# A change to a kernel

A Trainium2 kernel in raw Bass. Each change is traced through the code before it is run; then its result is given, and at the end why.

## The inputs

From the reference program:

~~~python
D_MODEL = 1024
BATCH = 1
SEQ = 256
DEPTH = 1
GRID_W = 64
CTX_LEN = 256
RMS_EPS = 1e-6
N_MOD = 6
NA_HEADS = 8
NA_HEAD_DIM = 64
NA_WIDTH = NA_HEADS * NA_HEAD_DIM
WIN_ROWS = 8
WIN_COLS = 16
NA_QCB = 16
NA_KCB = 32
HG_HEADS = 4
HG_DK = 128
HG_DV = 128
HG_KEY_WIDTH = HG_HEADS * HG_DK
HG_WIDTH = HG_HEADS * HG_DV
HG_CHUNK = 64
GQA_Q_HEADS = 8
GQA_KV_HEADS = 2
GQA_HEAD_DIM = 64
GQA_Q_WIDTH = GQA_Q_HEADS * GQA_HEAD_DIM
GQA_KV_WIDTH = GQA_KV_HEADS * GQA_HEAD_DIM
GQA_BLOCK = 128
ROPE_THETA = 10000.0
N_BRANCHES = 3
BRANCH_W = 512
N_GROUPS = 4
EXPERTS_PER_GROUP = 4
N_EXPERTS = N_GROUPS * EXPERTS_PER_GROUP
TOP_K = 2
EXPERT_HIDDEN = 512
IN_SPLITS = (NA_WIDTH, NA_WIDTH, NA_WIDTH,
             HG_KEY_WIDTH, HG_KEY_WIDTH, HG_KEY_WIDTH, HG_WIDTH, HG_WIDTH,
             GQA_Q_WIDTH, GQA_KV_WIDTH, GQA_KV_WIDTH,
             D_MODEL, D_MODEL, D_MODEL)
kernel_name = 'hybrid_na_hgrn2_gqa_hmoe_dit'
_drawn_inputs = setup_inputs
def setup_inputs(seed: int = 0) -> dict:
    key = jax.random.key(seed)
    ks = iter(jax.random.split(key, 32))
    d = D_MODEL
    def nrm(shape, s):
        return jax.random.normal(next(ks), shape, jnp.float32) * s
    return {
        'x': nrm((BATCH, SEQ, d), 1.0),
        'c': nrm((BATCH, d), 1.0),
        'ctx': nrm((BATCH, CTX_LEN, d), 1.0),
        'c_ctx': nrm((d,), 1.0),
        'w_ada': nrm((DEPTH, d, N_MOD * d), 0.5 * d ** -0.5),
        'b_ada': nrm((DEPTH, N_MOD * d), 0.02),
        'g_mix': 1.0 + nrm((DEPTH, d), 0.1),
        'g_ffn': 1.0 + nrm((DEPTH, d), 0.1),
        'w_in': nrm((DEPTH, d, IN_COLS), d ** -0.5),
        'na_rpb': nrm((DEPTH, NA_HEADS, 2 * WIN_ROWS - 1, 2 * WIN_COLS - 1), 0.1),
        'hg_lb_logits': nrm((DEPTH, 2, HG_KEY_WIDTH), 1.0),
        'hg_norm_g': 1.0 + nrm((DEPTH, HG_DV), 0.1),
        'gqa_qnorm_g': 1.0 + nrm((DEPTH, GQA_HEAD_DIM), 0.1),
        'gqa_knorm_g': 1.0 + nrm((DEPTH, GQA_HEAD_DIM), 0.1),
        'w_branch': nrm((DEPTH, N_BRANCHES, BRANCH_W, d), BRANCH_W ** -0.5),
        'w_out': nrm((DEPTH, d, d), d ** -0.5),
        'w_group_router': nrm((DEPTH, d, N_GROUPS), d ** -0.5),
        'b_group_router': nrm((DEPTH, N_GROUPS), 0.01),
        'w_expert_router': nrm((DEPTH, d, N_EXPERTS), d ** -0.5),
        'b_expert_router': nrm((DEPTH, N_EXPERTS), 0.01),
        'w_exp_gate': nrm((DEPTH, N_EXPERTS, d, EXPERT_HIDDEN), d ** -0.5),
        'w_exp_up': nrm((DEPTH, N_EXPERTS, d, EXPERT_HIDDEN), d ** -0.5),
        'w_exp_down': nrm((DEPTH, N_EXPERTS, EXPERT_HIDDEN, d), EXPERT_HIDDEN ** -0.5),
        'g_final': 1.0 + nrm((d,), 0.1),
    }
def setup_inputs(seed=0):
    import zlib
    import numpy as np
    out = dict(_drawn_inputs(seed))
    spreads = {}
    factors = {'b_ada': 3.642,
     'g_mix': 2.972,
     'na_rpb': 8.0,
     'hg_norm_g': 4.031,
     'gqa_qnorm_g': 8.0,
     'gqa_knorm_g': 8.0,
     'b_group_router': 53.874,
     'b_expert_router': 64.0,
     'g_ffn': 4.481}
    for name, (base, spread) in spreads.items():
        noise = np.random.default_rng([zlib.crc32(name.encode()), seed]).standard_normal(out[name].shape)
        drawn = base * np.exp(spread * noise) if base else spread * noise
        out[name] = jnp.asarray(drawn.astype(out[name].dtype))
    for name, factor in factors.items():
        out[name] = (out[name] * factor).astype(out[name].dtype)
    return out
~~~

## The kernel

This version passes the check below. Parts that the changes do not touch are left out, as marked.

~~~python
import numpy as np
import concourse.bass as bass
from concourse import mybir
from concourse.alu_op_type import AluOpType as ALU
from contextlib import ExitStack
F32 = mybir.dt.float32
I32 = mybir.dt.int32
I8 = mybir.dt.int8
ACT = mybir.ActivationFunctionType
AX = mybir.AxisListType
P = 128
D = 1024
KD = D // P
L = 256
# ... lines 15 to 40 left out
SLOT = 4096
RING = (3, 4, 5, 6, 7, 0, 9, 8, 1, 2, 10)
PASS_SLOTS = ((3, 4), (5, 6), (1, 2))
LAST = PAIRS - 1
STORED = LAST * P
HALVES = 6 * PAIRS
SLOT_OF = [n % FSLOTS for n in range(len(FRONT))]
USES = [len([n for n in range(1, len(FRONT)) if SLOT_OF[n] == s]) for s in range(FSLOTS)]
MIXES = 4
MIX_K = KD // MIXES
def taken(n):
    return n + 1
def earlier(n):
    return [m for m in range(n) if SLOT_OF[m] == SLOT_OF[n]]
def group_fills(name):
    if name in ("ff", "fb", "hi", "nk", "nv"):
        n = 4
    elif name[:2] in ("br",):
        n = 4
    else:
        n = 2
    return [(name, i, "dve" if name[:2] in ("br", "ou") else "act") for i in range(n)]
# ... lines 63 to 69 stand in the diff
LOOP_SUMS = 6
PARTS = 4
PART_K = KD // PARTS
PARTS_AFTER = ("hq", "hg", "hi", "nk", "nq", "nv", "gq", "gkv")
def fill_no(name, i=0):
    return [f[:2] for f in FILLS].index((name, i))
def emptied(n):
    who = FILLS[n][2]
    return who, sum(f[2] == who for f in FILLS[:n + 1])
UNITS = [(k, t, c) for k in ("na", "gq") for t in range(NT) for c in range(4)]
STEPS = len(UNITS)
FILLER = [n for n in range(fill_no("gq"), fill_no("br0"))]
FILLER_AT = {i: [] for i in range(STEPS)}
for _i, _n in enumerate(FILLER):
    FILLER_AT[_i * STEPS // len(FILLER)].append(_n)
G_STEP = [i for i in range(STEPS) if fill_no("gkv", 1) in FILLER_AT[i]][0]
GATE_FILLS = fill_no("gate5", 1)
LEVELS = 8
SHARED = [("mix", g) for g in range(MIXES)] + [("kc", i) for i in range(4)]
# ... lines 89 to 99 left out
def build(nc, d):
    ctx = ExitStack()
    with ctx:
        TOTAL = 56327
        sb = ctx.enter_context(nc.sbuf_tensor("sb", [P, TOTAL], F32))
        banks = [ctx.enter_context(nc.psum_tensor(f"bank{i}", [P, 512], F32)) for i in range(8)]
# ... lines 106 to 108 left out
        pv_bank = banks[7]
        route_bank = (banks[7], banks[6])
        def at(start, *dims):
            n = int(np.prod(dims))
            v = sb[:, start:start + n]
            if len(dims) == 2:
                v = v.rearrange("p (a b) -> p a b", b=dims[1])
            if len(dims) == 3:
                v = v.rearrange("p (a b c) -> p a b c", b=dims[1], c=dims[2])
            return v
        slot = [at(i * SLOT, SLOT) for i in range(9)]
        A0 = FSLOTS * SLOT
# ... lines 121 to 124 left out
        Y = at(A0 + 7168, 8, L)
        X = at(A0 + 9216, 8, L)
        HALF = HGH * L
        probs = at(A0 + 7168, 2, 512)
        probsT = at(A0 + 8192, 2, 512)
        ada_mix = [at(o, KD, 512) for o in (A0, A0 + SLOT, A0 + 2 * SLOT)]
        gkv = at(A0 + 11264, 4, 256)
        B0 = A0 + 3 * SLOT
        hT = at(B0, KD, 2 * L)
        F0 = B0 + 4096
        T_lat = at(F0, 8, L)
        forget = at(F0, 2, 8, L)
        ada_mix.append(at(F0, KD, 512))
        sq = at(F0 + SLOT, KD, 512)
        F_ctx = at(F0 + 2048, 8, L)
        Kc = at(F0 + 4096, 8, L)
        kcn = at(F0 + 6144, 8, L)
        gates = at(F0 + 2048, 3 * KD, L)
        o_sb, o_tmp = at(F0, 4, L), at(F0 + 1024, 4, L)
# ... lines 144 to 149 stand in the diff
        x_nat = at(C0 + 2048, NT, D)
        ada_rows = at(C0 + 2048, 2, 512)
        AT = at(C0 + 4096, 4, 512)
        k_both = at(C0 + 6144, HGH, L)
        k_level = at(A0 + 11264, HGH, L)
        yT = at(C0 + 4096, KD, L)
        g_sq = at(C0 + 4096, 1536)
        g_rot = at(C0 + 5632, NT, 512)
        k_rot = at(C0 + 6656, NT, 128)
        h_sb = at(C0, KD, P)
        g_last = at(C0 + 4096, D)
        he = at(C0 + 5120, EH)
        sl = at(C0 + 5632, EH)
        heT = at(C0 + 6656, KH, P)
        y_sb = at(C0 + 7168, D)
        S0 = at(C0 + 7168, 8, P)
        row2 = at(C0 + 7168, D)
        bT = at(C0 + 8192, 4, L)
        na_q = at(C0 + 9216, 4, L)
        aT = na_q
        slot.append(at(C0 + 8192, SLOT))
# ... lines 171 to 175 left out
        normed, xg, sq_out = at(0, NT, D), at(2048, NT, 512), (at(3072, 1024), slot[9][:, 2048:3072])
        y_back = at(7 * SLOT, 2 * NT, D)
        acc = at(C0 + 8192, NT, D)
# ... lines 179 to 187 left out
        def sm(name):
            o, dims = SM[name]
            return small[:, o:o + int(np.prod(dims))] if len(dims) == 1 else at(E0 + o, *dims)
        ident, ones, slots_iota = sm("ident"), sm("ones"), sm("iota")
        qcos, qsin = keep(128, NT, HD), keep(128, NT, HD)
        kcos, ksin = keep(128, NT, HD), keep(128, NT, HD)
        keep(SLOT // 2 - 6 * NT * HD)
        tail_half = at(E0 + SM["cos"][0], SLOT // 2)
# ... lines 196 to 200 left out
        warm = keep(1)
# ... lines 202 to 206 left out
        ones_now = at(C0 + 768, P)
# ... lines 208 to 222 left out
        spare = keep(NT * D, NT, D)
# ... lines 224 to 226 left out
        ada_sum = {g: at(F0 + 4096 + 512 * i, 512) for i, g in enumerate(ROW_GROUPS)}
# ... lines 228 to 233 left out
        token_rows = ctx.enter_context(nc.sbuf_tensor("token_rows", [P, LAST], I32))
        token_of = keep(NT * NE, NT, NE)
        masks = ctx.enter_context(nc.sbuf_tensor("masks", [P, LEVELS - 1, P], I8))
        passes = ctx.enter_context(nc.sbuf_tensor("passes", [1, 1], I32))
        def sem(name):
            return ctx.enter_context(nc.semaphore(name))
        x_in = [sem(f"x_in{i}") for i in range(4)]
        mix_in, ff_in = [sem(f"mix_in{i}") for i in range(MIXES)], [sem(f"ff_in{i}") for i in range(4)]
        first_in = sem("first_small_in")
        mix_ready, mix_out = sem("mix_ready"), sem("mix_out")
        sq_by = {"act": sem("sq_by_act"), "dve": sem("sq_by_dve")}
        c_in, small_in, bias_in, masks_in, xnat_in, glast_in = [sem(n) for n in (
            "c_in", "small_in", "bias_in", "masks_in", "xnat_in", "glast_in")]
        w_in_ = [sem(f"weights_in{i}") for i in range(SLOTS)]
        w_used = sem("weights_used")
        ada_in, ada_part_used, ada_summed = [sem("ada_in0"), sem("ada_in1")], sem("ada_part_used"), sem("ada_summed")
        fill_ready = sem("fill_ready")
        out_by = {"act": sem("fill_out_act"), "dve": sem("fill_out_dve")}
        shared_ready, shared_out = sem("shared_ready"), sem("shared_out")
# ... lines 253 to 258 stand in the diff
        xy_ready, k_level_ready = sem("xy_ready"), sem("k_level_ready")
        o_sq, o_rec, b_ready = sem("o_sq"), sem("o_rec"), sem("b_ready")
        g_sum, g_root, g_rec, gqa_ready = sem("g_sum"), sem("g_root"), sem("g_rec"), sem("gqa_ready")
        g_tab = sem("g_tab")
        scores_ready, max_ready, exp_ready = sem("scores_ready"), sem("max_ready"), sem("exp_ready")
        norm_ready, pv_ready, pv_out = sem("norm_ready"), sem("pv_ready"), sem("pv_out")
        sig_gates = sem("sig_gates")
        brow_in, row5_in = sem("brow_in"), sem("row5_in")
        row5_ready, row5_out = sem("row5_ready"), sem("row5_out")
        x1_ready, x1_sum, x1_root, xn_ready = sem("x1_ready"), sem("x1_sum"), sem("x1_root"), sem("xn_ready")
        x1_bias_ready, x1_rec = sem("x1_bias_ready"), sem("x1_rec")
        xT_ready = sem("xT_ready")
        xT_out = {"act": sem("xT_out_act"), "dve": sem("xT_out_dve")}
        shift_ready, shift_sum, const_ready = sem("shift_ready"), sem("shift_sum"), sem("const_ready")
        router_ready, gexp_in, gexp_out = sem("router_ready"), sem("gexp_in"), sem("gexp_out")
        member_ready, pos_ready, passes_ready = sem("member_ready"), sem("pos_ready"), sem("passes_ready")
        choice_ready = sem("choice_ready")
        token_of_ready, token_sum, token_rows_ready = sem("token_of_ready"), sem("token_sum"), sem("token_rows_ready")
        rows_cleared = sem("rows_cleared")
# ... lines 278 to 308 left out
        @block.sync
        def _(sp):
            def load(s, row):
                sp.dma_start(slot[s], d["expert_w"][bass.ds(row, 1), :, :].rearrange("a p n -> p (a n)")
                             if not isinstance(row, int) else d["expert_w"][row, :, :]).then_inc(w_in_[s], 16)
            def load_half(q, e, blocks=range(4)):
                n, kind, h = q // 6, q // 2 % 3, q % 2
                s = RING[q % len(RING)]
                a, b = 512 * blocks[0], 512 * (blocks[-1] + 1)
                sp.dma_start(half[s][e][:, a:b], d["expert_w"][6 * n + 3 * e + kind, :, 2048 * h + a:2048 * h + b])\
                  .then_inc(w_in_[s], 16)
            def wait_half_used(q):
                n, kind, h = q // 6, q // 2 % 3, q % 2
                if kind == 2:
                    sp.wait_ge(down_ready, 2 * n + h + 1)
                elif h == 0:
                    sp.wait_ge(half_used, 2 * n + kind + 1)
                else:
                    sp.wait_ge((gate_ready, up_ready)[kind], n + 1)
# ... lines 328 to 337 stand in the diff
                    sp.dma_start(small[:, SMALL_FIRST:SMALL], d["small_w"][:, SMALL_FIRST:SMALL]).then_inc(small_in, 16)
            sp.dma_start(masks[:, :, :], d["level_masks"]).then_inc(masks_in, 16)
            for n, name in enumerate(FRONT):
                if name == "ff":
                    continue
                if earlier(n):
                    sp.wait_ge(w_used, taken(earlier(n)[-1]))
                if name == "gate5":
                    sp.wait_ge(pv_out, 2)
                    load_both(0)
                    load_half(1, 0)
                    sp.wait_ge(shared_out, shared_no("ada", POOLED[LOOP_SUMS - 1]) + 1)
                    load_half(4, 0)
                    sp.wait_ge(gqa_ready, 1)
                    load_half(10, 1)
                cols = SLOT // 2 if name == "gkv" else SLOT
                s = SLOT_OF[n]
                sp.dma_start(slot[s][:, 0:cols], d["front_w"][n, :, 0:cols]).then_inc(w_in_[s], 16)
                if name == "hq":
                    sp.wait_ge(ones_set, 1)
                    for q in range(2 * NT):
                        sp.dma_start(d["y_rows"][q * P:q * P + P, :].rearrange("p (a b) -> p a b", b=256),
                                     zeros.unsqueeze(1).broadcast_to([P, 4, 256])).then_inc(rows_cleared, 16)
# ... lines 361 to 419 left out
        def _(pool):
            steps = [0]
            def link(ins):
                steps[0] += 1
                ins.then_inc(p_step, 1)
                pool.wait_ge(p_step, steps[0])
            pool.wait_ge(small_in, 16)
            for c_, s_, g in ((qcos, qsin, "gqn"), (kcos, ksin, "gkn")):
                gn = sm(g).unsqueeze(1).broadcast_to([P, NT, HD])
                gs = sm(g + "_swapped").unsqueeze(1).broadcast_to([P, NT, HD])
                pool.tensor_tensor(c_, sm("cos"), gn, ALU.mult)
                last = pool.tensor_tensor(s_, sm("sin"), gs, ALU.mult)
            last.then_inc(g_tab, 1)
            pool.wait_ge(c_ready, 1)
            for q in range(PARTS * len(POOLED)):
# ... lines 435 to 441 left out
                link(pool.tensor_tensor(w, w, cvec[:, k0:k0 + PART_K, 0:1].broadcast_to([P, PART_K, 512]), ALU.mult))
# ... lines 443 to 453 left out
            rq = g_ms[:, 0:16].unsqueeze(2).broadcast_to([P, 16, HD])
            rk = g_ms[:, 16:24].rearrange("p (a b) -> p a b", b=2).unsqueeze(3).broadcast_to([P, 4, 2, HD])
# ... lines 456 to 459 left out
            for x, rot, c_, s_, nh in ((gq, g_rot, qcos, qsin, NH), (gkv, k_rot, kcos, ksin, 2)):
                for t in range(NT):
# ... lines 462 to 464 left out
                    for f in range(2):
                        ins = pool.tensor_tensor(rv[:, :, :, f, :], xv[:, :, :, 1 - f, :],
                                                 sv[:, :, f, :].unsqueeze(1).broadcast_to([P, nh, 2, 16]), ALU.mult)
                    link(ins)
                    xh = x[:, t, 0:nh * HD].rearrange("p (h c) -> p h c", c=HD)
                    link(pool.tensor_tensor(xh, xh, c_[:, t, :].unsqueeze(1).broadcast_to([P, nh, HD]), ALU.mult))
                    link(pool.tensor_tensor(x[:, t, 0:nh * HD], x[:, t, 0:nh * HD], rot[:, t, :], ALU.add))
            kx = gkv[:, NT:4, 0:128].rearrange("p t (h c) -> p t h c", c=HD)
            gk = sm("gkn").unsqueeze(1).unsqueeze(1).broadcast_to([P, 2, 2, HD])
            pool.tensor_tensor(kx, kx, gk, ALU.mult).then_inc(gqa_ready, 1)
            pool.wait_ge(rows_cleared, 16 * 2 * NT)
            for n in range(LAST):
                pool.wait_ge(token_rows_ready, 2 * n + 2)
                pool.wait_ge(y_out, 2 * n + 2)
                pool.indirect_dma_start(d["y_rows"][:, :], bass.IndirectOffsetOnAxis(token_rows[:, n:n + 1], 0), y_sb, None,
                                        bounds_check=2 * L - 1, oob_is_err=False).then_inc(y_stored, 16)
            pool.wait_ge(up_ready, LAST)
            pool.wait_ge(y_stored, 16 * LAST)
            for q in range(2 * NT):
                pool.dma_start(y_back[:, q, :], d["y_rows"][q * P:q * P + P, :]).then_inc(y_in[q], 16)
            pool.nop()
        @block.scalar
# ... lines 487 to 507 stand in the diff
                name, i, who = FILLS[n]
                assert who == "act"
                ps = banks[BANK_OF[n]]
                act.wait_ge(fill_ready, n + 1)
                two = ps[:, :].rearrange("p (a b) -> p a b", a=2)
                done = out_by["act"]
                if name in ("ff", "fb"):
                    act.activation(forget[:, :, 4 * (name == "fb") + i, :], two, ACT.Sigmoid).then_inc(done, 1)
                elif name in ("hq", "hg"):
                    raw, sig = (QR, sig_q) if name == "hq" else (bT, sig_g)
                    act.activation(raw[:, 2 * i:2 * i + 2, :], two, ACT.Copy)
                    act.activation(sig[:, 2 * i:2 * i + 2, :], two, ACT.Sigmoid).then_inc(done, 1)
                elif name == "hi":
                    act.activation(v_hg[:, i, :], ps[:, :], ACT.Copy).then_inc(done, 1)
                elif name == "nk":
                    act.activation(na_k[:, i, :], ps[:, :], ACT.Copy).then_inc(done, 1)
                elif name == "nq":
                    act.activation(na_q[:, 2 * i:2 * i + 2, :], two, ACT.Copy, scale=QSCALE).then_inc(done, 1)
                elif name == "nv":
                    if i == 0:
                        act.wait_ge(silu_hg, 2)
                    act.activation(na_v[:, i, :], ps[:, :], ACT.Copy).then_inc(done, 1)
                elif name == "gq":
                    act.activation(gq[:, i, :], ps[:, :], ACT.Copy).then_inc(done, 1)
                elif name == "gkv":
                    act.activation(gkv[:, 2 * i:2 * i + 2, :], two, ACT.Copy).then_inc(done, 1)
                elif name[:4] == "gate":
# ... lines 535 to 537 left out
                    act.activation(gates[:, c:c + 2, :], two, ACT.Copy).then_inc(done, 1)
            def level_keys(v):
# ... lines 540 to 542 left out
                act.activation(dst, two_halves(A0 + 7168, 3 * HALF, m, HALF), ACT.Copy).then_inc(k_level_ready, 1)
# ... lines 544 to 553 left out
            act.activation(o_tmp, o_sb, ACT.Square).then_inc(o_sq, 1)
            fill(fill_no("nv", 3))
            for i in range(2):
                act.wait_ge(shared_ready, shared_no("osq", i) + 1)
                act.activation(o_tmp[:, 2 * i:2 * i + 2, :],
                               shared[shared_no("osq", i) % 2][:, :].rearrange("p (a b) -> p a b", a=2),
                               ACT.Sqrt, bias=sm("eps"), scale=1.0 / P).then_inc(shared_out, 1)
            for i in range(STEPS):
                for e in range(2):
# ... lines 563 to 565 left out
                    act.activation(probs[:, e, :], score[e][:, :], ACT.Exp, bias=nmax[:, 2 * i + e:2 * i + e + 1],
# ... lines 567 to 569 left out
                if i == G_STEP:
                    act.wait_ge(g_sum, 1)
                    act.activation(g_ms, g_ms, ACT.Sqrt, bias=sm("eps"), scale=1.0 / HD).then_inc(g_root, 1)
# ... lines 573 to 576 left out
            act.activation(stat[:, 4:5], sm("eps"), ACT.Sqrt)
            for t in range(NT):
                for i in range(2):
                    u = 2 * t + i
                    cols = slice(512 * i, 512 * i + 512)
                    if u == 3:
                        act.wait_ge(xT_ready, 3)
                        act.activation(xT[1][0].rearrange("p a b -> p (a b)"), shared[0][:, :], ACT.Copy)\
                           .then_inc(xT_out["act"], 1)
                    act.wait_ge(x1_ready, u + 1)
                    act.activation(spare[:, t, cols], x_nat[:, t, cols], ACT.Square, accum_out=x1_part[:, u:u + 1])\
                       .then_inc(x1_sum, 1)
                    act.wait_ge(x1_sum, u + 1)
                    if i == 0:
                        act.activation(x1_bias[:, t:t + 1], x1_part[:, u:u + 1], ACT.Identity, bias=sm("eps"),
                                       scale=1.0 / D).then_inc(x1_bias_ready, 1)
                act.wait_ge(x1_bias_ready, t + 1)
                act.activation(stat[:, t:t + 1], x1_part[:, u:u + 1], ACT.Sqrt, bias=x1_bias[:, t:t + 1],
                               scale=1.0 / D).then_inc(x1_root, 1)
            act.wait_ge(x1_rec, NT)
            act.wait_ge(xT_ready, 2 * NT)
            act.activation(x_nat[:, 1, :], x_nat[:, 1, :], ACT.Copy, scale=x1_inv[:, 1:2]).then_inc(xn_ready, 1)
# ... lines 599 to 604 left out
            def pair(n):
# ... lines 606 to 610 left out
                act.activation(heT, banks[6][:, :].rearrange("p (a b) -> p a b", b=P), ACT.Copy).then_inc(heT_ready, 1)
# ... lines 612 to 615 left out
            def squares(t, i):
                u = 2 * i + t
                return act.activation(sq_out[i][:, 512 * t:512 * t + 512], acc[:, t, 512 * i:512 * i + 512], ACT.Square,
# ... lines 619 to 624 left out
            act.activation(stat[:, 5:6], sm("eps"), ACT.Sqrt)
# ... lines 626 to 629 left out
            act.activation(fin_bias, fin_part[:, 0:NT], ACT.Identity, bias=sm("eps"), scale=1.0 / D)\
               .then_inc(fin_bias_ready, 1)
            for t in range(NT):
# ... lines 633 to 636 left out
                act.activation(stat[:, 2 + t:3 + t], fin_part[:, NT + t:NT + t + 1], ACT.Sqrt, bias=fin_bias[:, t:t + 1],
                               scale=1.0 / D).then_inc(fin_root, 1)
            for t in range(NT):
                act.wait_ge(xg_ready, t + 1)
                act.wait_ge(fin_rec, t + 1)
                act.activation(normed[:, t, 0:512], xg[:, t, :], ACT.Copy, scale=stat[:, 2 + t:3 + t])\
                   .then_inc(fin_by["act"], 1)
        @block.tensor
        def _(pe):
# ... lines 646 to 649 left out
            def fill(n):
# ... lines 651 to 659 left out
                if name in ("fb", "nk"):
                    for k in range(KD):
                        ins = pe.matmul(ps[:, :], lhs(w, k, i * P), hT[:, k, :], start=(k == 0), stop=(k == KD - 1))
                elif name in ("hq", "hg", "nq") or name[:4] == "gate":
                    for c in range(2):
                        for k in range(KD):
                            ins = pe.matmul(ps[:, c * L:(c + 1) * L], lhs(w, k, (2 * i + c) * P), hT[:, k, 0:L],
                                            start=(k == 0), stop=(k == KD - 1))
                elif name in ("hi", "nv", "gq"):
                    for k in range(KD):
                        ins = pe.matmul(ps[:, :], hT[:, k, i * P:(i + 1) * P], w[:, k * 512:(k + 1) * 512],
                                        start=(k == 0), stop=(k == KD - 1))
                elif name == "gkv":
                    for c in range(2):
                        for k in range(KD):
                            t = 2 * i + c
                            ins = pe.matmul(ps[:, c * 256:(c + 1) * 256], hT[:, k, t * P:(t + 1) * P],
                                            w[:, k * 256:(k + 1) * 256], start=(k == 0), stop=(k == KD - 1))
                elif name[:2] == "br":
                    b = int(name[2])
                    src = (aT, bT, cT)[b]
                    for c in range(2):
                        for k in range(4):
                            ins = pe.matmul(ps[:, c * L:(c + 1) * L], lhs(w, k, (2 * i + c) * P, D), src[:, k, :],
# ... lines 684 to 721 left out
            def ctx_keys(parts):
                pe.wait_ge(kc_ready, 1)
                for q in parts:
                    dr, t = q // 2, q % 2
                    ps = take_shared(shared_no("kc", q))
                    for h in range(HGH):
                        ins = pe.transpose(ps[:, h * P:(h + 1) * P], Kc[:, dr * 4 + h, t * P:(t + 1) * P], ident)
# ... lines 729 to 739 left out
            def kc_tile(dr, t, h):
                o = F0 + 6144 + ((dr * 2 + t) * HGH + h) * P
# ... lines 742 to 764 left out
            def turn_gqa():
                pe.wait_ge(gqa_ready, 1)
                for i in range(2):
                    ps = take_shared(shared_no("gqT", i))
                    for r in range(2):
                        for t in range(NT):
                            src = gq[:, t, (2 * i + r) * P:(2 * i + r + 1) * P]
                            ins = pe.transpose(ps[:, r * L + t * P:r * L + (t + 1) * P], src, ident)
                    ins.then_inc(shared_ready, 1)
                ps = take_shared(shared_no("gkT"))
                for t in range(4):
                    ins = pe.transpose(ps[:, t * P:(t + 1) * P], gkv[:, t, 0:P], ident)
                ins.then_inc(shared_ready, 1)
            def ada_turn(g):
# ... lines 779 to 783 left out
                else:
                    for c in range(4):
                        ins = pe.transpose(ps[:, c * P:(c + 1) * P], src[:, c * P:(c + 1) * P], ident)
# ... lines 787 to 796 left out
            def turn_probs(i):
                for e in range(2):
                    pe.wait_ge(norm_ready, 2 * i + e + 1)
                    ps = take_shared(shared_no("pT", 2 * i + e))
                    for c in range(4):
                        ins = pe.transpose(ps[:, c * P:(c + 1) * P], probs[:, e, c * P:(c + 1) * P], ident)
                    ins.then_inc(shared_ready, 1)
            def values(i):
# ... lines 805 to 808 left out
                for j in range(4):
                    for e in range(2):
                        v = na_v[:, j, (2 * c + e) * HD:(2 * c + e + 1) * HD] if kind == "na" else \
                            gkv[:, j, P + e * HD:P + (e + 1) * HD]
                        ins = pe.matmul(pv_bank[e * HD:(e + 1) * HD, c * P:(c + 1) * P], v,
                                        probsT[:, e, j * P:(j + 1) * P], start=(j == 0), stop=(j == 3))
                ins.then_inc(pv_ready, 1)
            def mix(g):
                pe.wait_ge(mix_in[g], 16)
                if g > 1:
                    pe.wait_ge(mix_out, g - 1)
                for k in range(KD):
                    q = 32 * (k % 4)
                    ins = pe.matmul(score[g % 2][q:q + 32, :], cvec[:, k, :], ada_mix[g][:, k, :],
                                    start=(k < 4), stop=(k >= KD - 4))
                ins.then_inc(mix_ready, 1)
            def mix_turn(g):
                pe.wait_ge(mix_out, g + 1)
                ps = take_shared(shared_no("mix", g))
                for c in range(4):
                    ins = pe.transpose(ps[:, c * P:(c + 1) * P], ada_rows[:, g % 2, c * P:(c + 1) * P], ident)
                ins.then_inc(shared_ready, 1)
            pe.wait_ge(ones_set, 1)
            def warm_up(n):
# ... lines 833 to 849 stand in the diff
                if k % 2 == 0:
                    pe.wait_ge(ff_in[k // 2], 16)
                for i in range(4):
                    if (k % MIX_K, i) == (0, 1) and g + 1 < MIXES:
                        mix(g + 1)
# ... lines 855 to 861 stand in the diff
                        ins.then_inc(fill_ready, 1)
            pe.wait_ge(fill_ready, 4)
            pe.sem_inc(w_used, 1)
            pe.wait_ge(small_in, 16)
            for n in range(4, fill_no("hg", 1)):
                fill(n)
            ctx_keys((0, 1))
            fill(fill_no("hg", 1))
            ctx_keys((2, 3))
            for v in range(4):
                level(v)
                fill(fill_no("hi", v))
            for v in range(4, 8):
                level(v)
                fill(fill_no("nk", v - 4))
            ctx_state()
            fill(fill_no("nq", 0))
            across()
            fill(fill_no("nq", 1))
# ... lines 881 to 909 left out
            pe.matmul(pv_bank[:, 64:64 + KD * ROUTES], ones, r_shift.rearrange("p k n -> p (k n)"),
                      start=True, stop=True).then_inc(shift_sum, 1)
            def keep_warm(n):
                for _ in range(n):
                    pe.matmul(banks[2][:, 0:256], ident, small[:, 0:256], start=True, stop=True)
            def turn_tokens(t, h):
# ... lines 916 to 920 left out
                for c in range(4):
                    k = 4 * h + c
                    ins = pe.transpose(shared[h][:, c * P:(c + 1) * P], x_nat[:, t, k * P:(k + 1) * P], ident)
                ins.then_inc(xT_ready, 1)
            def route(t, h):
# ... lines 926 to 933 left out
                for c in range(4):
                    k = 4 * h + c
                    ins = pe.matmul(route_bank[t][:, 0:ROUTES], xT[t][h][:, c, :], sm("router")[:, k, 0:ROUTES],
# ... lines 937 to 956 left out
            pe.matmul(pv_bank[:, 256:288], sm("upto"), member.rearrange("p t n -> p (t n)"), start=True, stop=False)
            pe.matmul(pv_bank[:, 272:288], ones, member[:, 0, :], start=False, stop=True).then_inc(pos_ready, 1)
# ... lines 959 to 990 left out
            def stay_warm(n):
                for _ in range(n):
                    pe.matmul(banks[1][:, :], ident, small[:, 0:512], start=True, stop=True)
# ... lines 994 to 1015 left out
            def turn_hidden(n):
                pe.wait_ge(he_ready, n + 1)
                pe.wait_ge(heT_ready, n)
                for k in range(KH):
                    ins = pe.transpose(banks[6][:, k * P:(k + 1) * P], he[:, k * P:(k + 1) * P], ident)
# ... lines 1021 to 1026 left out
            def turn_weighted(n):
                pe.wait_ge(weighted, n - (LAST - 1))
                pe.wait_ge(cutT_ready, n - LAST)
                for t in range(NT):
                    ins = pe.transpose(banks[7][:, t * P:(t + 1) * P], SW_now[:, t, :], ident)
# ... lines 1032 to 1066 left out
                        gate(n, whole(0))
                        retake(1, n)
                        up(n, whole(1))
                        turn_weighted(n)
                        turn_hidden(n)
                        retake(2, n)
                        for i in range(2):
                            down(n, i, whole(2, 2048 * i))
                        scatter(n)
            pe.nop()
        @block.vector
        def _(dve):
            steps = [0]
            def link(ins):
                steps[0] += 1
                ins.then_inc(v_step, 1)
                dve.wait_ge(v_step, steps[0])
            def shared_wait(n):
                dve.wait_ge(shared_ready, n + 1)
# ... lines 1086 to 1096 stand in the diff
                if g in ROW_GROUPS:
                    r = ROW_GROUPS.index(g)
                    if r == 0:
                        dve.wait_ge(brow_in, 16)
                    dst = row2[:, 512 * r:512 * r + 512]
                    dve.tensor_tensor(dst, ps[:, :], b_rows[:, r, :], ALU.add).then_inc(shared_out, 1)
                else:
                    parts, dst = ps[:, :].rearrange("p (c q) -> p c q", c=4), mod[:, 4 * g:4 * g + 4, 0]
# ... lines 1105 to 1114 stand in the diff
                dve.sem_inc(shared_out, 1)
                both = mod[:, 0:2 * KD, :].rearrange("p (a b) s -> p a b s", a=2)[:, :, ks, :]
                bias = b_ada[:, 0:2 * KD].rearrange("p (a b) -> p a b", a=2)[:, :, ks].unsqueeze(3).broadcast_to([P, 2, MIX_K, 2])
                link(dve.tensor_tensor(both, both, bias, ALU.add))
# ... lines 1119 to 1129 stand in the diff
            dve.wait_ge(lb_ready, 1)
            link(dve.reciprocal(lb_p, lb_e))
            link(dve.tensor_tensor(lb_p, lb_e, lb_p, ALU.mult))
            link(dve.tensor_tensor(lower, lb_p, lb_p, ALU.subtract))
            link(dve.tensor_scalar(span, lower, -1.0, 1.0, ALU.mult, ALU.add))
            for dr in range(2):
                name = ("ff", "fb")[dr]
                for h in range(HGH):
                    j = dr * 4 + h
                    dve.wait_ge(out_by["act"], emptied(fill_no(name, h))[1])
                    ins = dve.tensor_scalar(forget[:, :, j, :], forget[:, :, j, :], span[:, j:j + 1],
                                            lower[:, j:j + 1], ALU.mult, ALU.add)
                link(ins)
                keys = (X if dr else Y)[:, dr * 4:dr * 4 + 4, :]
                link(dve.tensor_scalar(keys, T_lat[:, dr * 4:dr * 4 + 4, :], -1.0, 1.0, ALU.mult, ALU.add))
                dve.tensor_scalar(Kc[:, dr * 4:dr * 4 + 4, :], F_ctx[:, dr * 4:dr * 4 + 4, :], -1.0, 1.0,
                                  ALU.mult, ALU.add)
                for h in range(HGH):
                    j = dr * 4 + h
# ... lines 1149 to 1168 left out
            for q in range(4):
                o = F0 + 6144 + q * 512
# ... lines 1171 to 1173 left out
            def products(v):
                for t in range(NT):
# ... lines 1176 to 1178 left out
                    if v == 0:
                        m = ident.unsqueeze(1).broadcast_to([P, HGH, P])
                        dve.tensor_tensor(dst, ps, m, ALU.mult).then_inc(shared_out, 1)
                    else:
                        m = masks[:, v - 1, :].unsqueeze(1).broadcast_to([P, HGH, P])
                        dve.wait_ge(shared_out, n - 1)
                        dve.copy_predicated(dst, m, ps).then_inc(shared_out, 1)
            def join(v):
# ... lines 1187 to 1192 left out
                left = pairs[:, :, 0:1].broadcast_to([P, nb, m])
                right = pairs[:, :, 1:2].broadcast_to([P, nb, m])
# ... lines 1195 to 1203 left out
            T_of = [at(F0, 2048)]
            for v in range(1, LEVELS):
                size = 2048 >> v
                T_of.append(at(C0 if v % 2 else F0, size))
# ... lines 1208 to 1224 left out
            def o_reciprocal(i):
                dve.wait_ge(shared_out, shared_no("osq", i) + 1)
                half = o_tmp[:, 2 * i:2 * i + 2, :]
                dve.reciprocal(half, half).then_inc(o_rec, 1)
# ... lines 1229 to 1232 left out
            def o_scaled():
                dve.wait_ge(o_rec, 2)
                link(dve.tensor_tensor(o_sb, o_sb, o_tmp, ALU.mult))
                dve.scalar_tensor_tensor(out=bT, in0=o_sb, scalar=sm("hg_g"), in1=bT, op0=ALU.mult, op1=ALU.mult)\
# ... lines 1237 to 1244 left out
            def gqa_norms():
                dve.wait_ge(g_root, 1)
                link(dve.reciprocal(g_ms, g_ms))
# ... lines 1248 to 1261 left out
            def normalise(i):
                dve.wait_ge(exp_ready, 2 * i + 2)
                r = sums[:, 2 * i:2 * i + 2]
                link(dve.reciprocal(r, r))
                for e in range(2):
                    dve.tensor_scalar(probs[:, e, :], probs[:, e, :], r[:, e:e + 1], None, ALU.mult).then_inc(norm_ready, 1)
            def values_out(k):
                dve.wait_ge(pv_ready, 4 * (k + 1))
                dst = (aT if k < 2 else cT)[:, :, (k % 2) * P:(k % 2 + 1) * P]
                dve.tensor_copy(dst, pv_bank[:, :].rearrange("p (c q) -> p c q", c=4)).then_inc(pv_out, 1)
# ... lines 1272 to 1296 left out
            link(dve.tensor_tensor(A_ffn, A_ffn, sm("g_ffn"), ALU.mult))
            routes = sm("router")[:, :, 0:ROUTES]
            dve.tensor_tensor(r_shift, routes, mod[:, 24:32, 0].unsqueeze(2).broadcast_to([P, KD, ROUTES]), ALU.mult)\
               .then_inc(shift_ready, 1)
            dve.wait_ge(shift_ready, 1)
            link(dve.tensor_tensor(routes, routes, A_ffn.unsqueeze(2).broadcast_to([P, KD, ROUTES]), ALU.mult))
# ... lines 1303 to 1318 left out
            link(dve.tensor_reduce(r_const, pv_bank[:, 64:64 + KD * ROUTES].rearrange("p (k n) -> p n k", k=KD), AX.X, ALU.add))
            dve.tensor_tensor(r_const, r_const, sm("router_b"), ALU.add).then_inc(const_ready, 1)
# ... lines 1321 to 1331 left out
            def rstd(t):
                dve.wait_ge(x1_root, t + 1)
                dve.reciprocal(x1_inv[:, t:t + 1], stat[:, t:t + 1]).then_inc(x1_rec, 1)
# ... lines 1335 to 1353 left out
            def wide(v, n):
                return v.unsqueeze(2).broadcast_to([P, NT, n])
# ... lines 1356 to 1365 left out
            first_best(r_sel, r_g, r_gm, sm("rank")[:, NE - NG:NE], r_t, r_sm, NG)
            link(dve.tensor_scalar(r_t, r_sel, -1.0, -NEG, ALU.add, ALU.mult))
            outside = r_t.unsqueeze(3).broadcast_to([P, NT, NG, EPG])
# ... lines 1369 to 1371 left out
            first_best(oh1, r_em, r_m1, sm("rank"), r_et, r_sm, NE)
# ... lines 1373 to 1375 left out
            first_best(oh2, r_em, r_m2, sm("rank"), r_et, r_sm, NE)
            dve.tensor_tensor(member, oh1, oh2, ALU.add).then_inc(member_ready, 1)
            def choices():
# ... lines 1379 to 1386 left out
                dve.scalar_tensor_tensor(out=token_of, in0=oh2, scalar=float(L),
                                         in1=sm("token").unsqueeze(2).broadcast_to([P, NT, NE]), op0=ALU.mult, op1=ALU.add)\
# ... lines 1389 to 1391 left out
            def weights():
# ... lines 1393 to 1396 left out
                link(dve.reciprocal(r_w1, r_w1))
# ... lines 1398 to 1402 left out
            def count_passes():
                dve.wait_ge(pos_ready, 2)
                link(dve.tensor_reduce(count, score[1][:, 288:304], AX.X, ALU.max))
                link(dve.tensor_scalar(over, sm("limits"), count, None, ALU.is_lt))
# ... lines 1407 to 1410 left out
            link(dve.tensor_tensor(posm, pv_bank[:, 256:288].rearrange("p (t n) -> p t n", t=NT), member, ALU.mult))
            def experts_of(v, j):
                return v[:, :, bass.ds(2 * j, 2)].unsqueeze(3).broadcast_to([P, NT, 2, CAP])
            def select(dst, j):
                iota = slots_iota.unsqueeze(1).unsqueeze(1).broadcast_to([P, NT, 2, CAP])
# ... lines 1416 to 1463 left out
            def gathered_back(rows):
                for q in rows:
                    dve.wait_ge(y_in[q], 16)
                    if q >= NT:
                        dve.drain()
# ... lines 1469 to 1471 left out
                dve.drain()
# ... lines 1473 to 1476 left out
            link(dve.tensor_tensor(slot_of, posm, sm("first_slot").unsqueeze(1).broadcast_to([P, NT, NE]), ALU.add))
# ... lines 1478 to 1500 left out
            dve.drain()
# ... lines 1502 to 1512 left out
            with dve.If(n_pass > 1):
                with dve.Fori(1, n_pass) as p:
                    dve.drain()
                    dve.tensor_scalar(posm, posm, -float(CAP), None, ALU.add)
                    dve.drain()
# ... lines 1518 to 1526 left out
                dve.drain()
                dve.sem_inc(later_passes, 1)
                scaled_tokens()
                dve.drain()
            dve.drain()
            dve.sem_inc(xg_ready, NT)
            for t in range(NT):
                dve.wait_ge(fin_root, t + 1)
                dve.reciprocal(stat[:, 2 + t:3 + t], stat[:, 2 + t:3 + t]).then_inc(fin_rec, 1)
# ... lines 1536 to 1540 left out
for _name, *_dims in (("ident", P), ("eps", 1), ("b_ada", 48), ("g_mix", KD),
# ... lines 1542 to 1550 left out
def shape_constants():
# ... lines 1552 to 1561 left out
    return {
        "ident": np.eye(P, dtype=f), "ones": np.ones((P, P), f),
        "upto": (i[:, None] <= i[None, :]).astype(f),
        "iota": np.tile(np.arange(1, CAP + 1, dtype=f), (P, 1)),
        "eps": np.full((P, 1), EPS, f),
# ... lines 1567 to 1594 left out
def down_halves(w):
    return w.reshape(KH, P, 2, 512).transpose(1, 2, 0, 3).reshape(P, SLOT)
def kernel(**inputs):
# ... lines 1598 to 1605 left out
    for name, n in (("nq", 512), ("nk", 512), ("nv", 512), ("hq", 512), ("ff", 512), ("fb", 512), ("hi", 512),
                    ("hg", 512), ("gq", 512), ("gkv", 256), ("gate", 3 * D)):
        part[name] = w_in[:, at_:at_ + n]
        at_ += n
    part["gq"] = part["gq"].reshape(D, 2, NH // 2, HD).transpose(0, 2, 1, 3).reshape(D, NH * HD)
# ... lines 1611 to 1613 left out
    for name in FRONT:
        if name[:4] == "gate":
            s = gate[int(name[4:])]
        elif name == "gkv":
            s = np.zeros((P, SLOT), np.float32)
            s[:, 0:SLOT // 2] = weight_slots(part["gkv"], 256)[0]
        elif name[:2] == "br":
            wb = a["w_branch"][0, int(name[2])]
            if name == "br2":
                wb = wb.reshape(2, NH // 2, HD, D).transpose(1, 0, 2, 3).reshape(BW, D)
            s = weight_slots(wb, D)[0]
# ... lines 1625 to 1630 left out
    wa = a["w_ada"][0][:, 0:2 * D].reshape(KD, P, 2, MIXES, D // MIXES)
    ada_mix = wa.transpose(3, 1, 0, 2, 4).reshape(MIXES, P, SLOT)
# ... lines 1633 to 1648 left out
    arrays = {
        "xcT": xc.T.reshape(KD, P, 2 * L).transpose(1, 0, 2),
        "x_nat": x.reshape(NT, P, D).transpose(1, 0, 2),
# ... lines 1652 to 1654 left out
        "front_w": np.stack(front), "ada_w": ada_parts, "ada_mix": ada_mix, "expert_w": np.stack(experts),
# ... lines 1656 to 1663 left out
    d["out"] = nc.dram_tensor("out", (L, D), F32, kind="ExternalOutput").ap()
    d["y_rows"] = nc.dram_tensor("y_rows", (2 * L, D), F32).ap()
    build(nc, d)
    r = run_bass_kernel_spmd(nc, [arrays], core_ids=[0])
    return r.results[0]["out"].reshape(1, L, D)
~~~

## The check

Each version is built for the chip and then run in the instruction-level simulator with its race detector on. The run must end, and the outputs must be finite and agree with the reference within bounds. A version can fail by a data race, a semaphore race, a deadlock, NaN or inf, wrong values, a read of memory that it has not written, or a refusal by the build. The simulator fills memory that was never written with NaN and refuses most reads of bytes that still belong to an earlier tile. The race detector takes semaphore waits and drains, with what follows from them, as order. Queue order serves between TensorE's matmuls and transposes, except in the row-tile case below; on another engine it does not order a compute instruction's write after an earlier compute instruction's read, whatever the distance. It also counts as data races, when nothing orders them, two engines on one PSUM bank and 32-partition quadrant, reads included; two matmuls from different row tiles of one tiling mode into one bank and quadrant; and two Pool instructions in which different Q7 cores both read or both write the same 16 partitions, the cores being counted from each operand's start partition. A wait on an engine's compute instruction covers its earlier compute instructions. Most reads of SBUF or PSUM bytes last written under another tensor's name are refused, padding included.

## Change 1, to the kernel above

~~~diff
--- before.py
+++ after.py
@@ -63,7 +63,7 @@
 FILLS = [f for g in FRONT if g[:3] != "out" for f in group_fills(g)]
 FILLS += [(f"out{i}", t, "dve") for t in range(NT) for i in range(2)]
 PBANKS = 3
-WARM = (7, 4, 1, 3)
+WARM = (10, 1, 1, 4, 4)
 BANK_OF = [7 if f[:2] == ("ff", 3) else n % PBANKS for n, f in enumerate(FILLS)]
 ROW_GROUPS = (4, 5, 10, 11)
 POOLED = (6, 7, 8, 9, 4, 5, 10, 11)
@@ -144,6 +144,7 @@
         b_rows = at(F0, 2, 512)
         C0 = F0 + 8192
         rstd_row = at(C0, 512)
+        rstd_parts = at(F0 + 2 * SLOT - P, P)
         QR = at(C0 + 1024, 4, L)
         row5 = at(C0 + 1024, D)
         v_hg = at(C0 + 2048, 4, 512)
@@ -253,6 +254,7 @@
         rms_ready, rms_root, c_ready = sem("rms_ready"), sem("rms_root"), sem("c_ready")
         h_ready = sem("h_ready")
         ones_set = sem("ones_set")
+        rms_rec, rms_spread, rstd_ready = sem("rms_rec"), sem("rms_spread"), sem("rstd_ready")
         lb_in, lb_ready = sem("lb_in"), sem("lb_ready")
         silu_hg = sem("silu_hg")
         kc_ready = sem("kc_ready")
@@ -328,10 +330,12 @@
             def load_both(q):
                 for e in range(2):
                     load_half(q, e)
+            sp.dma_start(ada_mix[0].rearrange("p a b -> p (a b)"), d["ada_mix"][0, :, :]).then_inc(mix_in[0], 16)
             for i in range(4):
                 sp.dma_start(hT[:, 2 * i:2 * i + 2, :], d["xcT"][:, 2 * i:2 * i + 2, :]).then_inc(x_in[i], 16)
             for g in range(MIXES):
-                sp.dma_start(ada_mix[g].rearrange("p a b -> p (a b)"), d["ada_mix"][g, :, :]).then_inc(mix_in[g], 16)
+                if g:
+                    sp.dma_start(ada_mix[g].rearrange("p a b -> p (a b)"), d["ada_mix"][g, :, :]).then_inc(mix_in[g], 16)
                 cols = slice(1024 * g, 1024 * g + 1024)
                 sp.dma_start(slot[0][:, cols], d["front_w"][0, :, cols]).then_inc(ff_in[g], 16)
                 if g == 1:
@@ -487,21 +491,27 @@
         def _(act):
             act.dma_start(cvec, d["cvec"]).then_inc(c_in, 16)
             act.dma_start(small[:, 0:SMALL_FIRST], d["small_w"][:, 0:SMALL_FIRST]).then_inc(first_in, 16)
-            for k in range(0, KD, 2):
-                act.wait_ge(x_in[k // 2], 16)
-                act.activation(sq[:, k, :], hT[:, k, :], ACT.Square).then_inc(sq_by["act"], 1)
             act.wait_ge(c_in, 16)
             act.activation(cvec, cvec, ACT.Silu).then_inc(c_ready, 1)
             act.wait_ge(ones_set, 1)
-            act.activation(warm, ones_now[:, 0:1], ACT.Sqrt)
-            act.wait_ge(rms_ready, 1)
-            act.wait_ge(first_in, 16)
-            act.activation(rstd_row, pv_bank[:, :], ACT.Sqrt, bias=sm("eps"), scale=1.0 / D).then_inc(rms_root, 1)
-            for g in range(MIXES):
+            def mix_copy(g):
                 act.wait_ge(mix_ready, g + 1)
                 if g > 1:
                     act.wait_ge(shared_ready, shared_no("mix", g - 2) + 1)
                 act.activation(ada_rows[:, g % 2, :], score[g % 2][:, :], ACT.Copy).then_inc(mix_out, 1)
+            mix_copy(0)
+            for k in range(0, KD, 2):
+                act.wait_ge(x_in[k // 2], 16)
+                act.activation(sq[:, k, :], hT[:, k, :], ACT.Square).then_inc(sq_by["act"], 1)
+            act.activation(warm, ones_now[:, 0:1], ACT.Sqrt)
+            act.wait_ge(rms_ready, 1)
+            act.wait_ge(first_in, 16)
+            act.activation(rstd_parts, pv_bank[:, 0:P], ACT.Sqrt, bias=sm("eps"), scale=1.0 / D).then_inc(rms_root, 1)
+            act.wait_ge(rms_spread, 1)
+            act.wait_ge(h_ready, 1)
+            act.activation(rstd_row, pv_bank[:, :], ACT.Copy).then_inc(rstd_ready, 1)
+            for g in range(1, MIXES):
+                mix_copy(g)
             act.wait_ge(lb_in, 1)
             act.activation(lb_e, lb_e, ACT.Exp).then_inc(lb_ready, 1)
             def fill(n):
@@ -833,17 +843,26 @@
                 for _ in range(n):
                     pe.matmul(banks[2][:, 0:256], ones_now, zeros, start=True, stop=True)
             warm_up(WARM[0])
+            pe.wait_ge(c_ready, 1)
+            mix(0)
+            warm_up(WARM[1])
+            pe.wait_ge(first_in, 16)
+            mix_turn(0)
             for k in range(KD):
+                if k % 2 == 0:
+                    warm_up(WARM[2])
                 pe.wait_ge(sq_by["dve" if k % 2 else "act"], k // 2 + 1)
-                ins = pe.matmul(pv_bank[:, :], ones_now, sq[:, k, :], start=(k == 0), stop=(k == KD - 1))
+                for b in range(4):
+                    ins = pe.matmul(pv_bank[32 * b:32 * b + 32, 0:P], ones_now[:, 0:32], sq[:, k, P * b:P * b + P],
+                                    start=(k == 0), stop=(k == KD - 1))
             ins.then_inc(rms_ready, 1)
-            warm_up(WARM[1])
-            pe.wait_ge(c_ready, 1)
-            pe.wait_ge(first_in, 16)
-            mix(0)
-            warm_up(WARM[2])
-            mix_turn(0)
             warm_up(WARM[3])
+            pe.wait_ge(rms_rec, 1)
+            for b in range(4):
+                ins = pe.matmul(pv_bank[:, P * b:P * b + P], ident[:, 32 * b:32 * b + 1].broadcast_to([P, P]), rstd_parts,
+                                start=(b == 0), stop=(b == 3))
+            ins.then_inc(rms_spread, 1)
+            warm_up(WARM[4])
             for k in range(KD):
                 g = k // MIX_K
                 pe.wait_ge(h_ready, k + 1)
@@ -855,7 +874,7 @@
                     if (k % MIX_K, i) == (1, 0) and g + 1 < MIXES:
                         mix_turn(g + 1)
                     if k == 0 and i == 3:
-                        pe.wait_ge(rms_root, 1)
+                        pe.wait_ge(rstd_ready, 1)
                     ins = pe.matmul(banks[BANK_OF[i]][:, :], lhs(slot[0], k, i * P), hT[:, k, :],
                                     start=(k == 0), stop=(k == KD - 1))
                     if k == KD - 1:
@@ -1086,11 +1105,9 @@
                 return shared[n % 2]
             dve.memset(zeros, 0.0)
             dve.memset(ones_now, 1.0).then_inc(ones_set, 1)
-            for k in range(1, KD, 2):
+            def square(k):
                 dve.wait_ge(x_in[k // 2], 16)
                 dve.tensor_tensor(sq[:, k, :], hT[:, k, :], hT[:, k, :], ALU.mult).then_inc(sq_by["dve"], 1)
-            dve.wait_ge(rms_root, 1)
-            link(dve.reciprocal(rstd_row, rstd_row))
             def add_ada(g):
                 n = shared_no("ada", g)
                 ps = shared_wait(n)
@@ -1105,10 +1122,8 @@
                     dve.tensor_reduce(dst, parts, AX.X, ALU.add).then_inc(shared_out, 1)
             b_ada = sm("b_ada")
             dve.wait_ge(first_in, 16)
-            for g in range(MIXES):
+            def mix_vectors(g):
                 ks = slice(MIX_K * g, MIX_K * g + MIX_K)
-                for k in range(KD)[ks]:
-                    dve.tensor_tensor(hT[:, k, :], hT[:, k, :], rstd_row, ALU.mult)
                 parts = shared_wait(shared_no("mix", g))[:, :].rearrange("p (c q s) -> p c s q", c=4, q=4)[:, :, 0:2, :]
                 dve.tensor_reduce(mod[:, ks, :], parts[:, 0:2], AX.X, ALU.add)
                 link(dve.tensor_reduce(mod[:, KD + MIX_K * g:KD + MIX_K * g + MIX_K, :], parts[:, 2:4], AX.X, ALU.add))
@@ -1119,11 +1134,31 @@
                 link(dve.scalar_tensor_tensor(out=A_mix[:, ks, :], in0=mod[:, KD + MIX_K * g:KD + MIX_K * g + MIX_K, :], scalar=1.0,
                                               in1=sm("g_mix")[:, ks].unsqueeze(2).broadcast_to([P, MIX_K, 2]),
                                               op0=ALU.add, op1=ALU.mult))
-                for k in range(KD)[ks]:
+            def normed_rows(g, row):
+                for k in range(MIX_K * g, MIX_K * g + MIX_K):
+                    dve.tensor_tensor(hT[:, k, :], hT[:, k, :], row, ALU.mult)
+            def modulated(g):
+                for k in range(MIX_K * g, MIX_K * g + MIX_K):
                     for s in range(2):
                         ins = dve.tensor_scalar(hT[:, k, s * L:(s + 1) * L], hT[:, k, s * L:(s + 1) * L],
                                                 A_mix[:, k, s:s + 1], mod[:, k, s:s + 1], ALU.mult, ALU.add)
                     ins.then_inc(h_ready, 1)
+            square(1)
+            square(3)
+            mix_vectors(0)
+            square(5)
+            square(7)
+            dve.wait_ge(rms_root, 1)
+            dve.reciprocal(rstd_parts, rstd_parts).then_inc(rms_rec, 1)
+            dve.wait_ge(rms_spread, 1)
+            normed_rows(0, pv_bank[:, :])
+            dve.drain()
+            modulated(0)
+            dve.wait_ge(rstd_ready, 1)
+            for g in range(1, MIXES):
+                normed_rows(g, rstd_row)
+                mix_vectors(g)
+                modulated(g)
             dve.wait_ge(small_in, 16)
             lg = sm("lb")
             dve.tensor_tensor(lb_e, lg, lg, ALU.subtract).then_inc(lb_in, 1)
~~~

### Trace

1. The diff, hunk by hunk.
- `WARM` gets five entries.
- `rstd_parts` is a new view at F0+8064..F0+8192.
- Three semaphores are added: `rms_rec`, `rms_spread`, `rstd_ready`.
- SP loads `ada_mix[0]` ahead of `xcT`, and `if g:` drops the later copy.
- ACT now runs Silu, `mix_copy(0)`, the even squares, Sqrt of `pv_bank[:, 0:P]` into `rstd_parts`, a Copy of bank 7 into `rstd_row`, then mixes 1 to 3.
- PE does mix 0 first, sums squares into four 32-partition pieces of bank 7, then spreads the reciprocals over bank 7.
- PE's wait before ff 3 becomes `rstd_ready`.
- DVE is split into `square`, `mix_vectors`, `normed_rows` and `modulated`, in a new order.

2. Loads. Does `mix_in[0]` still reach exactly 16? There is one load before the loop, and `if g:` skips g=0. `ada_mix[0]` is A0..A0+4096 and `hT` starts at A0+12288, so the early load meets no other early buffer among those printed. `ff_in[0]` is still issued at g=0. This closes.

3. WARM. The uses are WARM[0], WARM[1], WARM[2] at k=0,2,4,6, WARM[3] and WARM[4], five indices in all. The dummy matmuls write `banks[2][:, 0:256]` from `ones_now` and `zeros`, after `ones_set`. ff fill 2 uses bank 2 later on the same queue with start=True at k=0. No other engine reads bank 2 before that fill.

4. Start-up order, looking for a cycle.
- ACT waits `c_in`, runs Silu (c_ready=1), waits `ones_set`, then `mix_ready>=1`.
- PE waits `c_ready>=1`, and `mix(0)` waits `mix_in[0]`, giving mix_ready=1. ACT copies `score[0]` (mix_out=1). PE waits `first_in`, and `mix_turn(0)` waits mix_out 1 and gives shared_ready=1.
- DVE waits `first_in`, does squares 1 and 3, then waits shared_ready 1 in `mix_vectors(0)`. PE reaches `mix_turn(0)` before any `sq_by` wait, so DVE goes on to squares 5 and 7.
- ACT's squares follow `mix_copy(0)`, which needs only `mix(0)`.
No cycle exists here.

5. Sum of squares. For k=0, PE waits `sq_by["act"]>=1`; for k=1, `sq_by["dve"]>=1`; for k=5, dve 3, which is square(5); for k=7, dve 4. The matmul has K=128 and M=32: partition 32b+j, column c receives the sum of `sq[:, k, 128b+c]`. `start` at k=0 clears bits over the bank in quadrant b only. Could the start for b=1 destroy the sum for b=0? The Trainium skill's PSUM page gives the zero region as the bank times the written quadrants, so quadrant 0 is untouched. All four pieces use all 128 rows, so there is one row tile; only the column tiles differ. All 32 rows of a quadrant get the same positive sum, so all 128 partitions by 128 columns are written before ACT reads `pv_bank[:, 0:P]`.

6. `rstd_parts` overlap. `sq` is F0+4096..F0+8192, and `sq[:, 7, 384:512]` is F0+8064..F0+8192, exactly `rstd_parts`. Does ACT overwrite squares still being read? ACT waits `rms_ready`, attached to the last matmul (k=7, b=3), which covers the earlier ones. DVE's write of that square came before it through `sq_by`. `ada_mix[3]` and `ada_mix.append(at(F0, KD, 512))` end at F0+4096. `ada_sum` takes F0+4096..F0+5120 of `sq`. `kcn` includes these bytes, but its use comes after `Kc` is filled by DVE, which is past DVE's `rms_spread` wait and therefore after the last PE read of `rstd_parts`.

7. Root and reciprocal. ACT writes `rstd_parts` (rms_root=1). DVE waits it, takes the reciprocal in place (rms_rec=1), and PE waits that. ACT's bank 7 read finished before rms_root, so PE's spread write is ordered after it through DVE.

8. Spread. The stationary operand is `ident[:, 32b:32b+1].broadcast_to([P, P])`, a free-dim step of 0 with dim 0 still stepping one row. Output [m, c] = sum over p of ident[p, 32b] * rstd_parts[p, c] = rstd_parts[32b, c], the value for token 128b+c. Could a zero weight meet a NaN? Every partition of `rstd_parts` is finite by step 5. `start` holds only at b=0: it clears bits over the whole bank in all quadrants and sets columns 0..127. For b=1..3 the bits are clear, so the results overwrite the old contents. Columns do not overlap, and `ident` is present through `first_in`. The skill's rule on partitions from dim 0 is met, and its weight-load column-step range includes 0.

9. Bank 7 readers. DVE waits `rms_spread`, and `normed_rows(0, pv_bank)` reads it with one PSUM input and one SBUF input, both [P,512] fp32. ACT also reads the bank for `rstd_row`. Could the two meet? ACT waits `h_ready>=1`, which `modulated(0)` raises only after `dve.drain()`, so both `normed_rows` reads are finished. PE's next bank 7 write is ff 3 at k=0, i=3, and it waits `rstd_ready`, raised by ACT's Copy. DVE's reads also precede it through h_ready. The other warm-ups and fills 0..2 use banks 2, 0, 1 and 2. Closed by `act.wait_ge(h_ready, 1)`.

10. Second cycle check. ACT's Copy needs h_ready 1; DVE raises it needing only `rms_spread` and mix 0. PE at k=0, i=1 runs `mix(1)`, which waits `mix_in[1]`, and at i=3 waits `rstd_ready`; ACT supplies it. ACT then runs `mix_copy(1)` (mix_out=2). PE at k=1 waits h_ready 2, which DVE gives without waiting for ACT, then `mix_turn(1)` waits mix_out 2. DVE g=1 takes shared_ready 2 and raises h_ready to 3 and 4. At k=2, `mix(2)` waits mix_out 1 before reusing `score[0]`. The last turn, mix 3, comes at k=5, before k=6 needs h_ready 7. No deadlock.

11. hT hazards. DVE overwrites `hT[:, 0, :]` after ACT squared it and `hT[:, 1, :]` after its own square. Same-engine write after read is not order, but sq_by to PE to `rms_ready` to ACT to `rms_root` to DVE gives it. `modulated(0)` reads what `normed_rows(0)` wrote after the drain. For g=1..3 the links inside `mix_vectors(g)` wait on later DVE instructions, which covers the `normed_rows(g)` writes. `A_mix` and `mod` are linked before use.

12. `ada_rows` halves. `mix_copy(2)` rewrites half 0 after `shared_ready >= shared_no("mix", 0)+1`, as needed. `rstd_row` at C0..C0+512 does not touch `ones_now` (C0+768) or `ada_rows` (C0+2048).

13. Earlier `c_ready`. It no longer follows ACT's squares. Pool waits it before its part loop, whose buffers and further waits stand partly in left-out lines. Pool writes `ada_sum` over sq bytes F0+4096..5120 only for groups 4 and 5 of ROW_GROUPS, which are the last four of eight POOLED groups. The guarding line is not printed, so it cannot be settled. Even the old `c_ready` did not cover PE's reads of sq, so some other wait must have served for those.

14. Weighing. The riskiest new access is ACT's Copy of bank 7 beside DVE's direct reads of it; `act.wait_ge(h_ready, 1)` after `dve.drain()` closes it. The unusual zero-step stationary operand and the unseen Pool guard remain as minor doubts. No printed line yields a fault, and the forecast is a pass.

Verdict before the run: it passes the check (chance of passing: 84 in 100).

### Result

The version passed the check.

## Why change 1 passed

A near version failed with a data race:

~~~text
PsumBankConflict: PSUM bank conflict (core 0): Activation READ(bank7) and the earlier DVE READ(bank7) both use PSUM bank 7, partitions 0-31, and nothing orders them: the earlier instruction is DVE instruction #13 and engine Activation is only synchronized with DVE instructions through #11.
Prior Instruction I-3570 : DVE TensorTensor out=[dt.float32@sb_set+25088:[[56327, 128], [1, 512]]] in=[dt.float32@sb_set+25088:[[56327, 128], [1, 512]], dt.float32@bank7_set:[[512, 128], [1, 512]]] op=AluOpType.mult 
[cut]
~~~

From that version to this one:

~~~diff
--- before.py
+++ after.py
@@ -509,4 +509,5 @@
             act.activation(rstd_parts, pv_bank[:, 0:P], ACT.Sqrt, bias=sm("eps"), scale=1.0 / D).then_inc(rms_root, 1)
             act.wait_ge(rms_spread, 1)
+            act.wait_ge(h_ready, 1)
             act.activation(rstd_row, pv_bank[:, :], ACT.Copy).then_inc(rstd_ready, 1)
             for g in range(1, MIXES):
~~~

The weakest place is PSUM bank 7 after the spread matmuls. DVE reads it directly in `normed_rows(0, pv_bank[:, :])`, and ACT reads the same bank and partitions for `rstd_row`. The check counts two engines on one bank and quadrant as a race, reads included. The Trainium skill's PSUM page says the same of the chip: ScalarE-read with VectorE-read collides.

`act.wait_ge(rms_spread, 1)` orders ACT only after PE. Through `rms_rec` it also covers DVE up to `dve.reciprocal(rstd_parts, rstd_parts)`, but not the two multiplies that follow. The near version lacks just `act.wait_ge(h_ready, 1)`. Its message names Activation READ(bank7) against DVE instruction #13, a TensorTensor mult with bank 7 as input, with ACT synchronized only through #11. #11 is likely the reciprocal and #13 the second of the `normed_rows(0, ...)` multiplies.

In this version `h_ready` is first raised in `modulated(0)`, after `dve.drain()`. One count therefore proves both bank reads finished. PE cannot then overwrite the bank early: fill ff 3 waits `rstd_ready`, which ACT's copy raises. No cycle arises, because the first `h_ready` needs nothing from that copy.

The trace in hindsight. The forecast was right. Step 9 decided it: it asked whether the ACT and DVE reads could meet and closed that with `act.wait_ge(h_ready, 1)` behind the drain, the line the near version lacks.

Step 8 has a false support: "its weight-load column-step range includes 0". That range, -1,023 to 1,024, belongs to Fast Weight Load, which needs a non-FP32 weight; `ident` is F32. The pass shows only that build and simulator accept the zero step.

Steps 3 and 9 tacitly rest on the banks of `score` and `shared`, and step 13 on Pool's guard, all in left-out lines. The pass settles the step 13 doubt for the race detector.

To carry over. When a change lets two engines read one PSUM bank directly, check that the second engine's wait covers the first engine's reads, and not just the matmul that filled the bank.
